# A change to a kernel

A Trainium2 kernel in Tile for eight cores. Each change is traced through the code before it is run; then its result is given, and at the end why.

## The inputs

From the reference program:

~~~python
D_MODEL = 1024
BATCH = 1
SEQ = 512
DEPTH = 1
EPS = 1e-6
SSM_EXPAND = 2
D_INNER = SSM_EXPAND * D_MODEL
SSM_HEAD_DIM = 64
N_SSM_HEADS = D_INNER // SSM_HEAD_DIM
N_SSM_GROUPS = 4
D_STATE = 128
SSM_CONV = 4
SSM_CHUNK = 128
CONV_DIM = D_INNER + 2 * N_SSM_GROUPS * D_STATE
D_SC = D_MODEL
SC_CONV = 3
N_ATT_HEADS = 16
ATT_HEAD_DIM = 64
ATT_V_DIM = 64
Q_LORA = 384
KV_LORA = 256
N_IDX_HEADS = 8
D_IDX = 64
TOPK_MAX = 256
Q_BLOCK = 128
ATT_SCALE = ATT_HEAD_DIM ** -0.5
IDX_SCALE = (N_IDX_HEADS * D_IDX) ** -0.5
N_EXPERT_GROUPS = 4
EXPERTS_PER_GROUP = 4
N_EXPERTS = N_EXPERT_GROUPS * EXPERTS_PER_GROUP
D_EXPERT = 512
TOP_K_EXPERTS = 2
SPLIT_SIZES = (D_INNER, CONV_DIM, N_SSM_HEADS,
               D_SC, D_SC, D_SC,
               Q_LORA, KV_LORA, D_IDX, N_IDX_HEADS,
               D_MODEL, D_MODEL, D_MODEL)
SPLIT_POINTS = tuple(int(v) for v in np.cumsum(SPLIT_SIZES)[:-1])
N_IN = int(sum(SPLIT_SIZES))
F32 = jnp.float32
~~~

The reference program's inputs, by name, type and shape, before any split over the cores:

~~~text
x: bfloat16 [1, 512, 1024]
norm1_g: bfloat16 [1, 1024]
w_in: bfloat16 [1, 1024, 12008]
ssm_conv_w: bfloat16 [1, 4, 3072]
ssm_conv_b: bfloat16 [1, 3072]
ssm_dt_bias: bfloat16 [1, 32]
ssm_a_log: bfloat16 [1, 32]
ssm_d: bfloat16 [1, 32]
ssm_norm_g: bfloat16 [1, 2048]
ssm_w_out: bfloat16 [1, 2048, 1024]
sc_conv_w: bfloat16 [1, 3, 1024]
sc_w_out: bfloat16 [1, 1024, 1024]
att_q_norm_g: bfloat16 [1, 384]
att_kv_norm_g: bfloat16 [1, 256]
idx_k_norm_g: bfloat16 [1, 64]
att_w_uq: bfloat16 [1, 384, 16, 64]
idx_w_q: bfloat16 [1, 384, 8, 64]
att_w_uk: bfloat16 [1, 16, 64, 256]
att_w_uv: bfloat16 [1, 16, 256, 64]
att_w_out: bfloat16 [1, 1024, 1024]
mix_w_out: bfloat16 [1, 1024, 1024]
norm2_g: bfloat16 [1, 1024]
moe_w_group: bfloat16 [1, 1024, 4]
moe_b_group: bfloat16 [1, 4]
moe_w_expert: bfloat16 [1, 1024, 16]
moe_b_expert: bfloat16 [1, 16]
moe_w_gate: bfloat16 [1, 16, 1024, 512]
moe_w_up: bfloat16 [1, 16, 1024, 512]
moe_w_down: bfloat16 [1, 16, 512, 1024]
final_norm_g: bfloat16 [1024]
~~~

## The kernel

This version passes the check below. Parts that the changes do not touch are left out, as marked.

~~~python
from concourse import mybir
import concourse.bass as bass
from concourse.masks import make_identity
AF = mybir.ActivationFunctionType
ALU = mybir.AluOpType
AX = mybir.AxisListType
bf = mybir.dt.bfloat16
f16 = mybir.dt.float16
f32 = mybir.dt.float32
G = [list(range(8))]
ALL = ("core_a", "core_b", "hbm")
EPS = 1e-6
DBG = None
def input_shard_spec():
    return {
        "sc_conv_w": (None, None, ALL),
        "ssm_d": (None, ALL),
        "moe_w_gate": (None, ALL, None, None),
        "moe_w_up": (None, ALL, None, None),
        "moe_w_down": (None, ALL, None, None),
    }
def kernel(tc, ins, outs):
# ... lines 23 to 25 left out
    V, S, P, T, D = nc.vector, nc.scalar, nc.gpsimd, nc.tensor, nc.sync
    W = ins["w_in"]
    def dbg(name, ap):
        if DBG is None:
            return
        t = nc.dram_tensor(name, list(ap.shape), ap.dtype)
        DBG[name] = 1
        D.dma_start(out=t[tuple(slice(None) for _ in ap.shape)], in_=ap)
    def exchange(dst, src, **kw):
        with tc.collective(replica_groups=G, shared_outs=[dst], sems=1) as cc:
            (recv,) = cc.sems
            inc = cc.remote_dma_broadcast_einops(dst, src, remote_sem=recv, **kw)
            cc.wait_inc(recv, inc, acquire=[dst])
    with tc.sbuf_pool(name="ov", bufs=1) as ov, tc.sbuf_pool(name="sb", bufs=1) as pool, \
            tc.sbuf_pool(name="wk", bufs=2) as wk, tc.psum_pool(name="ps", bufs=4) as pp, tc.manual_schedule(engines={mybir.EngineType.SP, mybir.EngineType.Pool}):
        def psum(tag, dt=f32, n=512):
            return pp.tile([128, n], dt, name="ps_" + tag, tag=tag, bufs=dict(p=3, l=2, t=2, o=1)[tag])
        def psa(dt=f32, n=512, tag="p"):
            return psum(tag, dt, n)
        def psb(dt=f32, n=512):
            return psum("l", dt, n)
        def sb(shape, dt, name, tag=None):
            if isinstance(tag, int):
                return ov.tile(shape, dt, name=name, offset=tag)
            return pool.tile(shape, dt, name=name, tag=tag or name)
        def tmpf(shape=(128, 512), dt=f32):
            return wk.tile(list(shape), dt, name="tmpf", tag="tmpf", bufs=6)
        def after(dma, ins):
            tc.add_manual_dep(dma.ins, ins.ins.name, mybir.DependencyInfo(
                mybir.DependencyClass.Sync, mybir.DependencyReason.DATA), reason="bulk load behind an exchange")
# ... lines 56 to 65 left out
        def wcols(t, at, off, n, step):
            return D.dma_start(out=t[:, :, at:at + n],
                        in_=W[0, :, bass.ds(step + off, n)].rearrange("(k p) n -> p k n", p=128))
# ... lines 69 to 78 left out
        D.dma_start(out=gkv[hi, 352:384], in_=ins["ssm_a_log"][0:1, :].to_broadcast([64, 32]))
        id32 = sb([128, 128], f32, "id32")
        make_identity(nc, id32[:])
        prm = sb([39, 128], bf, "prm")
        cw = ins["ssm_conv_w"]
# ... lines 84 to 89 left out
        id16 = sb([128, 128], f16, "id16")
        V.tensor_copy(id16[:], id32[:])
        mhalf = sb([128, 1], f32, "mhalf")
        V.memset(mhalf[:], -0.5)
# ... lines 94 to 97 left out
        def rstd(dst, ss, inv, n, np_=slice(0, 128)):
            V.tensor_scalar(out=dst, in0=ss, scalar1=inv, scalar2=EPS, op0=ALU.mult, op1=ALU.add)
            P.tensor_tensor(out=dst, in0=dst, in1=mhalf[np_].to_broadcast([np_.stop - np_.start, n]), op=ALU.pow)
        junk = tmpf([128, 1024], f16)
        sso = sb([64, 1], f32, "sso")
        S.activation(junk[0:64], x_own[:], AF.Square, accum_out=sso[:])
        rso = sb([64, 1], f32, "rso")
        rstd(rso[:], sso[:], 1.0 / 1024, 1, slice(0, 64))
# ... lines 106 to 122 left out
        def send(n, dst, src, **kw):
            inc = cc.remote_dma_broadcast_einops(dst, src, remote_sem=cc.sems[n], **kw)
            cc.wait_inc(cc.sems[n], inc, acquire=[dst])
# ... lines 126 to 141 left out
        for hl in range(2):
            for k in range(8):
                lt = hoT[:, hl, k, :]
                kw = dict(start=(i == 0), stop=(i == 15), skip_group_check=True)
                T.matmul(pl[0:64, 0:384], lt, wlat[:, k, 0:384], **kw)
                T.matmul(pl[64:128, 0:360], lt, wlat[:, k, 384:744], **kw)
                T.matmul(pl[0:64, 384:392], lt, wlat[:, k, 704:712], start=False, stop=(i == 15), skip_group_check=True)
                i += 1
        iota = sb([128, 128], f16, "iota")
        ssl = sb([128, 3], f32, "ssl")
        rsl = sb([128, 3], f32, "rsl")
        for j, (ps_, a, n) in enumerate(((hi, 256, 64), (hi, 0, 256), (lo, 0, 384))):
            junk = tmpf([128, 1024], f16)
            S.activation(junk[ps_, 0:n], pl[ps_, a:a + n], AF.Square, scale=float(n) ** -0.5, accum_out=ssl[ps_, j:j + 1])
        for ps_, a, b in ((hi, 0, 2), (lo, 2, 3)):
            rstd(rsl[ps_, a:b], ssl[ps_, a:b], 1.0, b - a, ps_)
        P.affine_select(out=cmask[64:128, :], in_=cmask[64:128, :], compare_op=ALU.is_ge, fill=-1e30, base=192,
                        pattern=[[-1, 704]], channel_multiplier=1)
        P.affine_select(out=cmask[0:64, :], in_=cmask[0:64, :], compare_op=ALU.is_ge, fill=-1e30, base=448,
                        pattern=[[-1, 704]], channel_multiplier=1)
        tri = sb([128, 128], f32, "tri")
        P.affine_select(out=tri[:], in_=ones32[:], compare_op=ALU.is_ge, fill=0.0, base=0,
                        pattern=[[1, 128]], channel_multiplier=-1)
        P.iota(iota[:], pattern=[[1, 128]], base=-1024, channel_multiplier=0, allow_small_or_imprecise_dtypes=True)
        dtx = sb([128, 3, 32], f32, "dtx")
        V.tensor_tensor(out=dtx[hi, 0], in0=pl[hi, 328:360], in1=gkv[hi, 320:352], op=ALU.add)
        V.tensor_scalar(out=dtx[hi, 1], in0=dtx[hi, 0], scalar1=-1.0, scalar2=None, op0=ALU.mult)
        V.tensor_tensor(out=dtx[hi, 1], in0=dtx[hi, 1], in1=dtx[hi, 0], op=ALU.min)
        widx = sb([128, 8], f32, "widx")
        V.tensor_scalar(out=widx[hi], in0=pl[hi, 320:328], scalar1=512.0 ** -0.5, scalar2=None, op0=ALU.mult)
        V.tensor_scalar(out=widx[lo], in0=pl[lo, 384:392], scalar1=512.0 ** -0.5, scalar2=None, op0=ALU.mult)
        S.activation(dtx[hi, 2], gkv[hi, 352:384], AF.Exp)
        S.activation(dtx[hi, 1], dtx[hi, 1], AF.Exp)
        knf = sb([128, 64], f32, "knf")
        V.scalar_tensor_tensor(out=knf[hi], in0=pl[hi, 256:320], scalar=rsl[hi, 0:1], in1=gkv[hi, 256:320],
                               op0=ALU.mult, op1=ALU.mult)
        kst = sb([128, 2, 2, 64], f16, "kst")
        V.tensor_copy(kst[hi, 0], knf[hi].unsqueeze(1).to_broadcast([64, 2, 64]))
        V.tensor_tensor(out=kst[hi, 1], in0=knf[hi].unsqueeze(1).to_broadcast([64, 2, 64]), in1=kst[hi, 0], op=ALU.subtract)
        kvf = tmpf([128, 256])
        V.scalar_tensor_tensor(out=kvf[hi], in0=pl[hi, 0:256], scalar=rsl[hi, 1:2], in1=gkv[hi, 0:256],
                               op0=ALU.mult, op1=ALU.mult)
        kvs = tmpf([128, 2, 256], f16)
        V.tensor_copy(kvs[hi, 0, :], kvf[hi])
        V.tensor_tensor(out=kvs[hi, 1, :], in0=kvf[hi], in1=kvs[hi, 0, :], op=ALU.subtract)
# ... lines 187 to 195 left out
        send(2, kvA[:], kvT[:], repeat="R p a f -> S p R a f")
        cqf = tmpf([64, 384])
        V.scalar_tensor_tensor(out=cqf[:], in0=pl[lo, 0:384], scalar=rsl[lo, 2:3], in1=gq[:], op0=ALU.mult, op1=ALU.mult)
        cqs = tmpf([64, 2, 384], f16)
        V.tensor_copy(cqs[:, 0, :], cqf[:])
        V.tensor_tensor(out=cqs[:, 1, :], in0=cqf[:], in1=cqs[:, 0, :], op=ALU.subtract)
# ... lines 202 to 209 left out
        dd = sb([128, 2, 32], f32, "dd")
        V.scalar_tensor_tensor(out=dd[hi, 0], in0=dtx[hi, 0], scalar=0.0, in1=dtx[hi, 1], op0=ALU.max, op1=ALU.add)
        V.scalar_tensor_tensor(out=dd[hi, 1], in0=dd[hi, 0], scalar=-1.0, in1=dtx[hi, 2], op0=ALU.mult, op1=ALU.mult)
        S.activation(dtx[hi, 2], gkv[hi, 352:384], AF.Exp)
        pt = psum("t", f32, 64)
        T.transpose(pt[0:64, 0:64], dd[hi].rearrange("p a b -> p (a b)"), id32[hi, 64:128])
        ddT = sb([64, 64], f32, "ddT")
        gate_dd = V.tensor_copy(ddT[:], pt[0:64, 0:64])
        send(3, ddA[:], ddT[:], repeat="R p f -> S p R f")
        coll.__exit__(None, None, None)
        after(wcols(wS, 256, 4096, 128, (pid // 2) * 128), gate_h)
        wuq = sb([128, 3, 1024], bf, "wuq", 14976)
        after(D.dma_start(out=wuq[:], in_=ins["att_w_uq"][0].rearrange("(k p) h d -> p k (h d)", p=128)), gate_kv)
# ... lines 223 to 247 left out
        def wfull(src, n, name, at):
            t = sb([128, n, 1024], bf, name, at)
            for j in range(0, n, 2):
                D.dma_start(out=t[:, j:j + 2, :],
                            in_=ins[src][0, j * 128:(j + 2) * 128, :].rearrange("(k p) n -> p k n", p=128))
            return t
        def proj(wt, off):
            ps = psum("p")
            i = 0
            for hl in range(2):
                for k in range(8):
                    T.matmul(ps[:], wt[:, k, off:off + 128], hA[:, :, hl, k, :], start=(i == 0), stop=(i == 15))
                    i += 1
            return ps
        def conv_silu(ps, taps, bias, dst):
            u = tmpf()
            S.activation(u[:], ps[:], AF.Identity, scale=hpar[:, taps[3]:taps[3] + 1], bias=hpar[:, bias:bias + 1])
            yield
            for j in range(1, 4):
                V.scalar_tensor_tensor(out=u[:, j:512], in0=ps[:, 0:512 - j], scalar=hpar[:, taps[3 - j]:taps[3 - j] + 1],
                                       in1=u[:, j:512], op0=ALU.mult, op1=ALU.add)
                yield
            th = tmpf()
            S.activation(th[:], u[:], AF.Tanh)
            yield
            V.scalar_tensor_tensor(out=dst, in0=th[:], scalar=1.0, in1=u[:], op0=ALU.add, op1=ALU.mult)
            yield
        def chain(*gens):
            for g in gens:
                yield from g
        def run(g, n=None):
            while n is None or n > 0:
                try:
                    next(g)
                except StopIteration:
                    return
                n = None if n is None else n - 1
        xsT = sb([128, 2, 512], f32, "xsT", 135168)
        BT = sb([128, 512], f32, "BT")
        CT = sb([128, 512], f32, "CT")
        ps_x0 = proj(wS, 0)
        pt = psum("t", bf, 40)
        idb = sb([128, 128], bf, "idb")
        V.tensor_copy(idb[:], id32[:])
        T.transpose(pt[:, 0:39], prm[:], idb[0:39, 0:39])
        par = sb([128, 39], f32, "par")
        V.tensor_copy(par[:], pt[:, 0:39])
        hpar = sb([128, 20], f32, "hpar")
        V.tensor_scalar(out=hpar[:], in0=par[:, 0:20], scalar1=0.5, scalar2=None, op0=ALU.mult)
        cv0 = conv_silu(ps_x0, [0, 2, 4, 6], 16, xsT[:, 0, :])
        run(cv0, 2)
        pqi = psum("l")
        for h in range(8):
            i = 0
            for hl in range(2):
                for k in range(3):
                    for b0 in (0, 64):
                        T.matmul(pqi[b0:b0 + 64, h * 64:(h + 1) * 64], wqi[:, k, h * 64:(h + 1) * 64],
                                 cqT[:, hl, k, :], start=(i == 0), stop=(i == 5), skip_group_check=True)
                    i += 1
        stk = sb([128, 8, 64], f16, "stk")
        stkf = stk[:].rearrange("p a b -> p (a b)")
        S.activation(stkf, pqi[:], AF.Copy)
        V.tensor_tensor(out=stkf[64:128], in0=pqi[64:128, :], in1=stkf[64:128], op=ALU.subtract)
        run(cv0, 1)
        score = sb([128, 256], f32, "score")
        V.tensor_copy(score[:], cmask[:, bass.ds(448 - pid * 64, 256)])
        ps_x1 = proj(wS, 128)
        def dots(hp):
            pd = psum("l")
            for j in range(2):
                h = hp * 2 + j
                for idx in range(2):
                    for half in range(2):
                        T.matmul(pd[half * 64:half * 64 + 64, j * 256:(j + 1) * 256], stk[:, h, :],
                                 kvA[:, half * 4:half * 4 + 4, idx, :], start=(idx == 0), stop=(idx == 1),
                                 skip_group_check=True)
            rl = tmpf()
            S.activation(rl[:], pd[:], AF.Relu)
            for j in range(2):
                h = hp * 2 + j
                V.scalar_tensor_tensor(out=score[:], in0=rl[:, j * 256:(j + 1) * 256], scalar=widx[:, h:h + 1],
                                       in1=score[:], op0=ALU.mult, op1=ALU.add)
        for hp in range(4):
            dots(hp)
            if hp < 2:
                run(cv0, 1)
        dbg("d_score", score[:])
        run(cv0)
        cv1 = conv_silu(ps_x1, [1, 3, 5, 7], 17, xsT[:, 1, :])
        top = sb([128, 128], f32, "top")
        work = sb([128, 256], f32, "work")
        def topk():
            cur = score
            for r in range(16):
                V.max(out=top[:, r * 8:(r + 1) * 8], in_=cur[:])
                yield
                if r < 15:
                    V.match_replace(out=work[:], in_to_replace=top[:, r * 8:(r + 1) * 8], in_values=cur[:], imm_value=-3e38)
                    cur = work
                    yield
        tk_gen = topk()
        def weave(a, b):
            for _ in b:
                run(a, 1)
        def att_q():
            pqT = psum("l")
            for m in range(8):
                i = 0
                for hl in range(2):
                    for k in range(3):
                        T.matmul(pqT[:, m * 64:(m + 1) * 64], wuq[:, k, m * 128:(m + 1) * 128], cqT[:, hl, k, :],
                                 start=(i == 0), stop=(i == 5))
                        i += 1
            S.activation(qsf[:, 0], pqT[:], AF.Copy)
            yield
            V.tensor_tensor(out=qsf[:, 1], in0=pqT[:], in1=qsf[:, 0], op=ALU.subtract)
            yield
        qs = sb([128, 2, 8, 64], f16, "qs", "T2a")
        qsf = qs[:].rearrange("p a b c -> p a (b c)")
        ql = sb([128, 2, 2, 8, 2, 64], f16, "ql", 90112)
        def q_lat(rt, par_):
            pl_ = psum("l")
            b0 = par_ * 64
            for hp in range(8):
                for hl in range(2):
                    T.matmul(pl_[:, hp * 64:(hp + 1) * 64], wuk[b0:b0 + 64, hp, rt * 128:(rt + 1) * 128],
                             qs[b0:b0 + 64, hl, hp, :], start=(hl == 0), stop=(hl == 1))
            plv = pl_[:].rearrange("p (a b) -> p a b", a=8)
            S.activation(ql[:, rt, 0, :, par_, :], plv, AF.Copy)
            yield
            V.tensor_tensor(out=ql[:, rt, 1, :, par_, :], in0=plv, in1=ql[:, rt, 0, :, par_, :], op=ALU.subtract)
            yield
        idd = sb([64, 8], f32, "idd")
        ddk = sb([128, 4, 8], f32, "ddk")
        cs = sb([128, 4, 4], f32, "cs")
        cend = sb([128, 4, 4], f32, "cend")
        dte = sb([128, 4, 4], f32, "dte")
        dend = sb([128, 4, 4], f32, "dend")
        def dt_part():
            V.tensor_copy(idd[:, 0:4], id32[0:64, bass.ds(pid * 4, 4)])
            V.tensor_copy(idd[:, 4:8], id32[0:64, bass.ds(pid * 4 + 32, 4)])
            yield
            ps = psum("t", f32, 64)
            for c in range(4):
                T.matmul(ps[:, c * 8:c * 8 + 8], ddA[:, 2 * c:2 * c + 2, :].rearrange("p a b -> p (a b)"), idd[:],
                         start=True, stop=True)
            V.tensor_copy(ddk[:].rearrange("p a b -> p (a b)"), ps[:, 0:32])
            yield
            ps = psum("t", f32, 64)
            T.matmul(ps[:, 0:16], tri[:], ddk[:, :, 4:8], start=True, stop=True)
            T.matmul(ps[:, 16:32], ones32[:], ddk[:, :, 4:8], start=True, stop=True)
            V.tensor_copy(cs[:].rearrange("p a b -> p (a b)"), ps[:, 0:16])
            V.tensor_copy(cend[:].rearrange("p a b -> p (a b)"), ps[:, 16:32])
            yield
            V.tensor_tensor(out=dte[:], in0=cend[:], in1=cs[:], op=ALU.subtract)
            S.activation(dte[:], dte[:], AF.Exp)
            S.activation(dend[:], cend[:], AF.Exp)
            yield
        zs = sb([128, 2, 512], f32, "zs", 139264)
        def zpart(j, ps):
            th = tmpf()
            S.activation(th[:], ps[:], AF.Tanh, scale=0.5)
            yield
            V.scalar_tensor_tensor(out=zs[:, j, :], in0=th[:], scalar=1.0, in1=ps[:], op0=ALU.add, op1=ALU.mult)
            yield
        kvt = sb([128, 2, 4, 256], f16, "kvt", 153600)
        def kv_tok():
            for hl in range(2):
                pt = psum("t", f16, 1024)
                for kt in range(4):
                    for rt in range(2):
                        for b in range(2):
                            T.transpose(pt[b * 64:b * 64 + 64, kt * 256 + rt * 128:kt * 256 + rt * 128 + 128],
                                        kvA[:, 2 * kt + b, 2 + 2 * hl + rt, :], id16[:])
                S.activation(kvt[:, hl].rearrange("p a b -> p (a b)"), pt[:], AF.Copy)
                yield
        ps_B = proj(wS, 256)
        weave(tk_gen, cv1)
        run(tk_gen, 2)
        aq = att_q()
        run(aq, 1)
        ps_C = proj(wS, 384)
        weave(tk_gen, chain(aq, conv_silu(ps_B, [8, 9, 10, 11], 18, BT[:])))
        run(tk_gen, 2)
        ql00, ql01, ql10, ql11 = q_lat(0, 0), q_lat(0, 1), q_lat(1, 0), q_lat(1, 1)
        run(ql00, 1)
        run(ql01, 1)
        ps_z = proj(wS, 512)
        weave(tk_gen, chain(ql00, ql01, conv_silu(ps_C, [12, 13, 14, 15], 19, CT[:])))
        run(tk_gen, 2)
        run(ql10, 1)
        run(ql11, 1)
        ps_z1 = proj(wS, 640)
        wao = wfull("att_w_out", 8, "wao", 49152)
        weave(tk_gen, chain(ql10, ql11, zpart(0, ps_z)))
        wso = wfull("ssm_w_out", 16, "wso", 0)
        run(tk_gen, 3)
        dtp = dt_part()
        run(dtp, 2)
        ps_s0 = proj(wX, 0)
        weave(tk_gen, chain(zpart(1, ps_z1), dtp))
        for _ in kv_tok():
            pass
        ps_s1 = proj(wX, 128)
        run(tk_gen)
        scc = tmpf()
        S.activation(scc[:], ps_s0[:], AF.Copy)
        vp = sb([128, 514], f32, "vp")
        V.memset(vp[:, 0:2], 0.0)
        id232 = sb([128, 2, 2, 64], f32, "id232")
        V.tensor_copy(id232[:], id32[:].rearrange("p (a t) -> p a t", a=2).unsqueeze(2).to_broadcast([128, 2, 2, 64]))
        id216 = sb([128, 2, 2, 64], f16, "id216")
        V.tensor_copy(id216[:], id232[:])
        def selw(idn, a):
            return (id232 if idn is id32 else id216)[:, a].rearrange("p a b -> p (a b)")
        pt = psum("t")
        for a in range(2):
            T.matmul(pt[:, a * 128:(a + 1) * 128], selw(id32, a), top[:], start=True, stop=True)
        ps_s2 = proj(wX, 256)
        tab = tmpf([128, 256])
        V.tensor_copy(tab[:], pt[:, 0:256])
        cand = sb([128, 129], f32, "cand")
        V.tensor_tensor(out=cand[:, 0:127], in0=tab[:, 0:127], in1=tab[:, 254:127:-1], op=ALU.min)
        V.tensor_copy(cand[:, 127:128], tab[:, 127:128])
        V.tensor_copy(cand[:, 128:129], tab[:, 255:256])
        thr = sb([128, 1], f32, "thr")
        V.tensor_reduce(out=thr[:], in_=cand[:], axis=AX.X, op=ALU.max)
        V.tensor_scalar(out=thr[:], in0=thr[:], scalar1=-1e29, scalar2=None, op0=ALU.max)
        sel = sb([128, 256], f16, "sel")
        V.tensor_scalar(out=sel[:], in0=score[:], scalar1=thr[:, 0:1], scalar2=None, op0=ALU.is_ge)
        V.tensor_tensor(out=vp[:, 2:514], in0=scc[:], in1=ps_s1[:], op=ALU.mult)
        pm = psum("l")
        for a in range(2):
            T.matmul(pm[:, a * 256:(a + 1) * 256], selw(id16, a), sel[:], start=True, stop=True)
        mneg = sb([128, 512], f32, "mneg", "T2a")
        V.tensor_scalar(out=mneg[:], in0=pm[:], scalar1=1e30, scalar2=-1e30, op0=ALU.mult, op1=ALU.add)
        dbg("d_mneg", mneg[:])
        ygs = sb([128, 8, 2, 64], f32, "ygs", 122880)
        ygA = sb([128, 8, 2, 64], f32, "ygA", 129024)
        us = sb([128, 8, 4, 64], f32, "us", 106496)
        uA = sb([128, 8, 4, 64], f32, "uA", 114688)
        def side():
            xdt = sb([128, 4, 4, 64], f32, "xdt", 114688)
            xde = sb([128, 4, 4, 64], f32, "xde", 143360)
            st = sb([128, 3, 4, 64], f32, "st", 118784)
            for c2 in range(2):
                pt = psum("p")
                for c in range(2 * c2, 2 * c2 + 2):
                    for j in range(2):
                        T.transpose(pt[:, (c % 2) * 256 + j * 128:(c % 2) * 256 + j * 128 + 128],
                                    xsT[:, j, c * 128:(c + 1) * 128], id32[:])
                for c in range(2 * c2, 2 * c2 + 2):
                    V.tensor_tensor(out=xdt[:, c], in0=pt[:, (c % 2) * 256:(c % 2) * 256 + 256].rearrange("p (h d) -> p h d", h=4),
                                    in1=ddk[:, c, 0:4].unsqueeze(2).to_broadcast([128, 4, 64]), op=ALU.mult)
                yield
            P.tensor_tensor(out=xde[:, 0:3], in0=xdt[:, 0:3],
                            in1=dte[:, 0:3, :].unsqueeze(3).to_broadcast([128, 3, 4, 64]), op=ALU.mult)
            Bk = sb([128, 3, 128], f32, "Bk", 126976)
            pt = psum("p")
            for c in range(3):
                T.transpose(pt[:, c * 128:(c + 1) * 128], BT[:, c * 128:(c + 1) * 128], id32[:])
            S.activation(Bk[:].rearrange("p a b -> p (a b)"), pt[:, 0:384], AF.Copy)
            yield
            cbm = sb([128, 4, 128], f32, "cbm")
            ps = psum("p")
            for c in range(4):
                T.matmul(ps[:, c * 128:(c + 1) * 128], BT[:, c * 128:(c + 1) * 128], CT[:, c * 128:(c + 1) * 128],
                         start=True, stop=True)
            V.tensor_tensor(out=cbm[:], in0=ps[:].rearrange("p (a b) -> p a b", a=4),
                            in1=tri[:].unsqueeze(1).to_broadcast([128, 4, 128]), op=ALU.mult)
            yield
            vc = tmpf()
            S.activation(vc[:], vp[:, 2:514], AF.Copy, scale=par[:, 22:23])
            for j in range(2):
                V.scalar_tensor_tensor(out=vc[:], in0=vp[:, j:j + 512], scalar=par[:, 20 + j:21 + j], in1=vc[:],
                                       op0=ALU.mult, op1=ALU.add)
            V.tensor_tensor(out=us[:, :, 0, :], in0=vc[:].rearrange("p (s t) -> p s t", s=8),
                            in1=ps_s2[:].rearrange("p (s t) -> p s t", s=8), op=ALU.mult)
            yield
            for c in range(3):
                ps = psum("p", f32, 256)
                T.matmul(ps[:, 0:256], Bk[:, c, :], xde[:, c].rearrange("p a b -> p (a b)"), start=True, stop=True)
                psv = ps[:, 0:256].rearrange("p (a b) -> p a b", a=4)
                if c == 0:
                    V.tensor_copy(st[:, 0], psv)
                else:
                    V.tensor_tensor(out=st[:, c], in0=st[:, c - 1],
                                    in1=dend[:, c, :].unsqueeze(2).to_broadcast([128, 4, 64]), op=ALU.mult)
                    V.tensor_tensor(out=st[:, c], in0=st[:, c], in1=psv, op=ALU.add)
            yield
            def decay(h):
                dec = ov.tile([128, 512], f32, name="dec%d" % h, offset=81920 + (h % 2) * 4096)
                Cd = ov.tile([128, 512], f32, name="Cd%d" % h, offset=81920 + (h % 2) * 4096 + 2048)
                ps = psum("p")
                for c in range(4):
                    T.matmul(ps[:, c * 128:(c + 1) * 128], ddk[:, c, 4 + h:5 + h].to_broadcast([128, 128]), tri[:],
                             start=True, stop=True)
                for c in range(4):
                    V.tensor_scalar(out=dec[:, c * 128:(c + 1) * 128], in0=ps[:, c * 128:(c + 1) * 128],
                                    scalar1=cs[:, c, h:h + 1], scalar2=0.0, op0=ALU.subtract, op1=ALU.min)
                S.activation(dec[:], dec[:], AF.Exp)
                P.tensor_tensor(out=dec[:], in0=dec[:], in1=cbm[:].rearrange("p a b -> p (a b)"), op=ALU.mult)
                S.activation(Cd[:], ps[:], AF.Exp)
                P.tensor_tensor(out=Cd[:], in0=Cd[:], in1=CT[:], op=ALU.mult)
                return dec, Cd
            for j in range(2):
                dcs = []
                for h2 in range(2):
                    dcs.append(decay(2 * j + h2))
                    yield
                    ps = proj(wX, 384 + (2 * j + h2) * 128) if 2 * j + h2 < 3 else None
                    if ps is not None:
                        S.activation(us[:, :, 1 + 2 * j + h2, :], ps[:].rearrange("p (s t) -> p s t", s=8), AF.Tanh, scale=0.5)
                    yield
                ps = psum("p")
                for c in range(4):
                    cs_ = slice(c * 128, (c + 1) * 128)
                    for h2 in range(2):
                        T.matmul(ps[h2 * 64:h2 * 64 + 64, cs_], xdt[:, c, 2 * j + h2, :], dcs[h2][0][:, cs_],
                                 start=True, stop=(c == 0), skip_group_check=True)
                    if c > 0:
                        for h2 in range(2):
                            T.matmul(ps[h2 * 64:h2 * 64 + 64, cs_], st[:, c - 1, 2 * j + h2, :], dcs[h2][1][:, cs_],
                                     start=False, stop=True, skip_group_check=True)
                yt = tmpf()
                V.scalar_tensor_tensor(out=yt[:], in0=xsT[:, j, :], scalar=dskip[:, j:j + 1], in1=ps[:],
                                       op0=ALU.mult, op1=ALU.add)
                V.scalar_tensor_tensor(out=ygs[:, :, j, :], in0=yt[:].rearrange("p (s t) -> p s t", s=8), scalar=0.5,
                                       in1=zs[:, j, :].rearrange("p (s t) -> p s t", s=8), op0=ALU.mult, op1=ALU.mult)
                yield
            exchange(ygA[:], ygs[:], rearrange="R p S a f -> S p R a f")
            exchange(uA[:], us[:], rearrange="R p S a f -> S p R a f")
            wco = wfull("sc_w_out", 8, "wco", 32768)
            yield
            yield
            ygf = ygA[:].rearrange("p r a t -> p (r a) t")
# ... lines 585 to 587 left out
            for g in range(4):
                for k in range(4):
                    T.matmul(pg[0:64, g:g + 1], sq[:, g * 4 + k, :], ones32[:, 0:1], start=(k == 0), stop=(k == 3),
                             skip_group_check=True)
            ssg = sb([64, 4], f32, "ssg")
            V.tensor_scalar(out=ssg[:], in0=pg[0:64, 0:4], scalar1=1.0 / 512, scalar2=EPS, op0=ALU.mult, op1=ALU.add)
            P.tensor_tensor(out=ssg[:], in0=ssg[:], in1=mhalf[0:64].to_broadcast([64, 4]), op=ALU.pow)
            ygn = sb([128, 16, 64], f32, "ygn", 135168)
            P.tensor_tensor(out=ygn[:], in0=ygf, in1=par[:, 23:39].unsqueeze(2).to_broadcast([128, 16, 64]), op=ALU.mult)
            yield
            dg = sb([64, 4, 64], f32, "dg")
            V.tensor_tensor(out=dg[:], in0=id32[0:64, 0:64].unsqueeze(1).to_broadcast([64, 4, 64]),
                            in1=ssg[:].unsqueeze(2).to_broadcast([64, 4, 64]), op=ALU.mult)
            pg = psum("p", f32, 256)
            T.matmul(pg[:, 0:256], ones32[0:64, :], dg[:].rearrange("p a b -> p (a b)"), start=True, stop=True)
            V.tensor_tensor(out=ygn[:].rearrange("p (g k) t -> p g k t", g=4), in0=ygn[:].rearrange("p (g k) t -> p g k t", g=4),
                            in1=pg[:, 0:256].rearrange("p (g t) -> p g t", g=4).unsqueeze(2).to_broadcast([128, 4, 4, 64]), op=ALU.mult)
# ... lines 605 to 610 left out
            V.scalar_tensor_tensor(out=mg[:], in0=uA[:, :, 1, :], scalar=1.0, in1=psY[:].rearrange("p (a t) -> p a t", a=8),
                                   op0=ALU.add, op1=ALU.mult)
            u2 = split(uA[:, :, 0, :], "u2", 110592)
            yield
            psU = psum("p")
            for _ in outproj(wco, lambda hl, k: u2[:, hl, k, :], 8, psU):
                yield
            tmp = tmpf([128, 8, 64])
            V.scalar_tensor_tensor(out=tmp[:], in0=uA[:, :, 2, :], scalar=1.0, in1=psU[:].rearrange("p (a t) -> p a t", a=8),
                                   op0=ALU.add, op1=ALU.mult)
            V.tensor_tensor(out=mg[:], in0=mg[:], in1=tmp[:], op=ALU.add)
            yield
        def split(src, name, tag):
            t = sb([128, 2] + list(src.shape[1:]), f16, name, tag)
            S.activation(t[:, 0], src, AF.Copy)
            V.tensor_tensor(out=t[:, 1], in0=src, in1=t[:, 0], op=ALU.subtract)
            return t
        def outproj(w, rhs, n, ps):
            for dt in range(8):
                i = 0
                for hl in range(2):
                    for k in range(n):
                        T.matmul(ps[:, dt * 64:(dt + 1) * 64], w[:, k, dt * 128:(dt + 1) * 128], rhs(hl, k),
                                 start=(i == 0), stop=(i == 2 * n - 1), skip_group_check=True)
                        i += 1
                if dt % 2:
                    yield
        mg = sb([128, 8, 64], f32, "mg", "x_own")
        po = psum("o")
        def attention():
            def logits(hp):
                pl = psum("l")
                i = 0
                for rt in range(2):
                    for (a, b) in ((0, 0), (0, 1), (1, 0)):
                        T.matmul(pl[:], ql[:, rt, a, hp].rearrange("p a b -> p (a b)"), kvA[:, :, 2 + 2 * b + rt, :],
                                 start=(i == 0), stop=(i == 5))
                        i += 1
                lg = tmpf()
                V.scalar_tensor_tensor(out=lg[:], in0=pl[:], scalar=0.125, in1=mneg[:], op0=ALU.mult, op1=ALU.add)
                mx = wk.tile([128, 1], f32, name="mx", tag="mx", bufs=2)
                V.tensor_reduce(out=mx[:], in_=lg[:], axis=AX.X, op=ALU.max, negate=True)
                sm = wk.tile([128, 1], f32, name="sm", tag="sm", bufs=2)
                S.activation(lg[:], lg[:], AF.Exp, bias=mx[:, 0:1], accum_out=sm[:])
                return lg, sm
            def probs(lg, sm):
                V.reciprocal(sm[:], sm[:])
                pr = wk.tile([128, 2, 512], f16, name="pr", tag="pr", bufs=2)
                S.activation(pr[:, 0], lg[:], AF.Copy, scale=sm[:, 0:1])
                V.scalar_tensor_tensor(out=pr[:, 1], in0=lg[:], scalar=sm[:, 0:1], in1=pr[:, 0], op0=ALU.mult, op1=ALU.subtract)
                return pr
            pend = logits(0)
            yield
            for hp in range(8):
# ... lines 665 to 668 left out
                if hp % 2 == 0:
                    pT = ov.tile([128, 2, 4, 256], f16, name="pT%d" % hp, offset=98304 + (hp // 2 % 2) * 4096)
# ... lines 671 to 677 left out
                if hp % 2 == 1:
                    ps = psum("t")
                    for rt in range(2):
                        i = 0
                        for (a, b) in ((0, 0), (0, 1), (1, 0)):
                            for kt in range(4):
                                T.matmul(ps[:, rt * 256:rt * 256 + 256], kvt[:, a, kt, rt::2], pT[:, b, kt, :],
                                         start=(i == 0), stop=(i == 11), skip_group_check=True)
                                i += 1
                    psv = ps[:].rearrange("p (r n) -> p r n", r=2)
                    ol = tmpf([128, 2, 2, 256], f16)
                    S.activation(ol[:, 0], psv, AF.Copy)
                    V.tensor_tensor(out=ol[:, 1], in0=psv, in1=ol[:, 0], op=ALU.subtract)
                    yield
                    for h in range(hp * 2 - 2, hp * 2 + 2):
                        pa, c = h % 2, (h % 4) * 64
                        i = 0
                        for hl in range(2):
                            for rt in range(2):
                                T.matmul(po[pa * 64:pa * 64 + 64, (h // 2) * 64:(h // 2) * 64 + 64], wuv[:, h, rt, :],
                                         ol[:, hl, rt, c:c + 64], start=(i == 0), stop=(i == 3), skip_group_check=True)
                                i += 1
                    yield
        att = attention()
        sd = side()
        run(att, 1)
        while True:
            n = object()
            a = next(sd, n)
# ... lines 707 to 712 left out
        run(outproj(wao, lambda hl, k: oT[:, hl, k * 64:(k + 1) * 64], 8, psO))
        tmp2 = tmpf([128, 8, 64])
        V.scalar_tensor_tensor(out=tmp2[:], in0=uA[:, :, 3, :], scalar=1.0, in1=psO[:].rearrange("p (a t) -> p a t", a=8),
                               op0=ALU.add, op1=ALU.mult)
        V.tensor_tensor(out=mg[:], in0=mg[:], in1=tmp2[:], op=ALU.add)
        mgs = sb([128, 2, 8, 64], f16, "mgs", 106496)
        V.tensor_scalar(out=mgs[:, 0], in0=mg[:], scalar1=0.5, scalar2=None, op0=ALU.mult)
        V.scalar_tensor_tensor(out=mgs[:, 1], in0=mg[:], scalar=0.5, in1=mgs[:, 0], op0=ALU.mult, op1=ALU.subtract)
        wgu = sb([128, 2, 2, 8, 512], bf, "wgu", 0)
# ... lines 722 to 728 left out
        for r in range(8):
            for hl in range(2):
                for dh in range(2):
                    T.matmul(px[dh * 64:dh * 64 + 64, :], mgs[:, hl, r, :], wmx[:, r, dh * 512:(dh + 1) * 512],
                             start=(i == 0), stop=(i == 15), skip_group_check=True)
                i += 1
        x2 = sb([128, 512], f32, "x2", 98304)
        V.tensor_tensor(out=x2[:], in0=x2own[:], in1=px[:], op=ALU.add)
        dbg("d_x2", x2[:])
        def rownorm(src, name):
            ss = sb([128, 1], f32, "ss" + name)
            junk = tmpf([128, 1024], f16)
            S.activation(junk[:, 0:512], src, AF.Square, accum_out=ss[:])
            ps = psa(f32, 4)
            for a in range(2):
                T.matmul(ps[:, 0:1], selw(id32, a), ss[:], start=(a == 0), stop=(a == 1))
            rs = sb([128, 1], f32, "rs" + name)
            V.tensor_copy(rs[:], ps[:, 0:1])
            rstd(rs[:], rs[:], 1.0 / 1024, 1)
            return rs
        rs2 = rownorm(x2[:], "2")
        h2 = sb([128, 512], f32, "h2", "CT")
        V.scalar_tensor_tensor(out=h2[:], in0=x2[:], scalar=rs2[:, 0:1], in1=g2[:], op0=ALU.mult, op1=ALU.mult)
        h2s = sb([128, 2, 512], f16, "h2s", "cbm")
        V.tensor_copy(h2s[:, 0, :], h2[:])
        V.tensor_tensor(out=h2s[:, 1, :], in0=h2[:], in1=h2s[:, 0, :], op=ALU.subtract)
# ... lines 755 to 768 left out
        for hl in range(2):
            for j in range(4):
                for dh in range(2):
                    for b0 in (0, 64):
                        T.matmul(ps[b0:b0 + 64, 0:20], h2T[:, hl, j, dh, :], wr[:, dh * 4 + j, :],
                                 start=(i == 0), stop=(i == 15), skip_group_check=True)
                    i += 1
        lr = sb([128, 20], f32, "lr")
        V.tensor_tensor(out=lr[:], in0=ps[:, 0:20], in1=br[:], op=ALU.add)
        ngm = sb([128, 1], f32, "ngm")
        V.tensor_reduce(out=ngm[:], in_=lr[:, 0:4], axis=AX.X, op=ALU.max, negate=True)
        ge = sb([128, 4], f32, "ge")
        gs = sb([128, 1], f32, "gs")
        S.activation(ge[:], lr[:, 0:4], AF.Exp, bias=ngm[:, 0:1], accum_out=gs[:])
        goff = sb([128, 4], f32, "goff")
        V.tensor_scalar(out=goff[:], in0=lr[:, 0:4], scalar1=ngm[:, 0:1], scalar2=0.0, op0=ALU.add, op1=ALU.is_ge)
        V.tensor_scalar(out=goff[:], in0=goff[:], scalar1=1e30, scalar2=-1e30, op0=ALU.mult, op1=ALU.add)
        el = sb([128, 16], f32, "el")
        V.tensor_tensor(out=el[:].rearrange("p (a b) -> p a b", a=4),
                        in0=lr[:, 4:20].rearrange("p (a b) -> p a b", a=4),
                        in1=goff[:].unsqueeze(2).to_broadcast([128, 4, 4]), op=ALU.add)
        t8 = sb([128, 8], f32, "t8")
        V.max(out=t8[:], in_=el[:])
        nm1 = sb([128, 1], f32, "nm1")
        V.tensor_scalar(out=nm1[:], in0=t8[:, 0:1], scalar1=-1.0, scalar2=None, op0=ALU.mult)
        ee = sb([128, 16], f32, "ee")
        S.activation(ee[:], el[:], AF.Exp, bias=nm1[:, 0:1])
        e2 = sb([128, 1], f32, "e2")
        S.activation(e2[:], t8[:, 1:2], AF.Exp, bias=nm1[:, 0:1])
        V.tensor_scalar(out=e2[:], in0=e2[:], scalar1=1.0, scalar2=gs[:, 0:1], op0=ALU.add, op1=ALU.mult)
        V.reciprocal(e2[:], e2[:])
        V.tensor_scalar(out=ee[:], in0=ee[:], scalar1=e2[:, 0:1], scalar2=None, op0=ALU.mult)
        comb = sb([128, 16], f32, "comb")
        V.scalar_tensor_tensor(out=comb[:], in0=el[:], scalar=t8[:, 1:2], in1=ee[:], op0=ALU.is_ge, op1=ALU.mult)
        dbg("d_comb", comb[0:64, :])
        inc_ = mcc.remote_dma_broadcast_einops(cA[:], comb[:], remote_sem=mcc.sems[1], repeat="R p f -> S p R f")
        mcc.wait_inc(mcc.sems[1], inc_, acquire=[cA[:]])
        mcoll.__exit__(None, None, None)
        tris = sb([64, 2, 64], f32, "tris")
        V.tensor_tensor(out=tris[:], in0=tri[0:64, 0:64].unsqueeze(1).to_broadcast([64, 2, 64]),
                        in1=id32[0:64, 0:64].unsqueeze(1).to_broadcast([64, 2, 64]), op=ALU.subtract)
        c2 = sb([128, 2, 8], f32, "c2")
        V.tensor_copy(c2[:], cA[:, :, bass.ds(pid * 2, 2)].rearrange("p r e -> p e r"))
        m2 = sb([128, 2, 8], f32, "m2")
        V.tensor_scalar(out=m2[:], in0=c2[:], scalar1=0.0, scalar2=None, op0=ALU.is_gt)
        ps = psum("t", f32, 32)
        T.matmul(ps[:, 0:16], tris[:].rearrange("p a b -> p (a b)"), m2[0:64].rearrange("p a b -> p (a b)"), start=True, stop=True)
        T.matmul(ps[:, 16:32], ones32[0:64, :], m2[0:64].rearrange("p a b -> p (a b)"), start=True, stop=True)
        pre = sb([128, 2, 2, 8], f32, "pre")
        V.tensor_copy(pre[:].rearrange("p a b c -> p (a b c)"), ps[:, 0:32])
# ... lines 819 to 821 left out
        for e in range(2):
            V.tensor_tensor_scan(out=inc[:, e], data0=pre[:, 1, e], data1=pre[:, 1, e], initial=0.0, op0=ALU.add, op1=ALU.bypass)
        slot = sb([128, 2, 8], f32, "slot")
        V.tensor_tensor(out=slot[:], in0=inc[:], in1=pre[:, 1], op=ALU.subtract)
        V.tensor_tensor(out=slot[:], in0=slot[:], in1=pre[:, 0], op=ALU.add)
        V.scalar_tensor_tensor(out=slot[:], in0=m2[:], scalar=-1024.0, in1=slot[:], op0=ALU.mult, op1=ALU.add)
        cnt = sb([1, 1], mybir.dt.int32, "cnt")
        V.tensor_tensor(out=cnt[:], in0=inc[0:1, 0, 7:8], in1=inc[0:1, 1, 7:8], op=ALU.max)
# ... lines 830 to 836 left out
        def experts(p):
            if p:
                V.tensor_scalar(out=slot[:], in0=slot[:], scalar1=-128.0, scalar2=None, op0=ALU.add)
            for r in range(8):
                for e in range(2):
                    V.tensor_scalar(out=oh[:, r, e, :], in0=iota[:], scalar1=slot[:, e, r:r + 1], scalar2=None, op0=ALU.is_equal)
            pgs = [psum(t) for t in ("p", "p", "l", "l")]
            for r in range(8):
                for j in range(4):
                    for dh in range(2):
                        k = dh * 4 + j
                        T.matmul(pgs[k // 2][:, (k % 2) * 256:(k % 2) * 256 + 256], h2A[dh * 64:dh * 64 + 64, r, j * 128:(j + 1) * 128],
                                 oh[dh * 64:dh * 64 + 64, r].rearrange("p a b -> p (a b)"), start=(r == 0 and k % 2 == 0), stop=(r == 7),
                                 skip_group_check=True)
            for q in range(4):
                dst = gT[:, 2 * q:2 * q + 2].rearrange("p a b c -> p (a b c)")
# ... lines 853 to 857 left out
            for e in range(2):
                for r in range(8):
                    T.transpose(pt[:, e * 512 + r * 64:e * 512 + r * 64 + 64], oh[0:64, r, e, :], id16[0:64, 0:64])
            pc = psum("t", f32, 2)
            for e in range(2):
                for r in range(8):
                    T.matmul(pc[:, e:e + 1], oh[0:64, r, e, :], c16[0:64, e, r:r + 1], start=(r == 0), stop=(r == 7))
            V.tensor_copy(gts[:], pc[:, 0:2])
            S.activation(ohT[:].rearrange("p a b -> p (a b)"), pt[:], AF.Copy)
            for e in range(2):
                pg = psum("p")
                pu = psum("p")
                for i, pd in enumerate((pg, pu)):
                    for m in range(4):
                        for k in range(8):
                            T.matmul(pd[:, m * 128:(m + 1) * 128], wgu[:, i, e, k, m * 128:(m + 1) * 128], gT[:, k, e, :],
                                     start=(k == 0), stop=(k == 7))
                s1 = tmpf()
                S.activation(s1[:], pg[:], AF.Silu)
                V.tensor_tensor(out=hid[:, e].rearrange("p a b -> p (a b)"), in0=s1[:], in1=pu[:], op=ALU.mult)
            for e in range(2):
                for h in range(2):
# ... lines 880 to 883 left out
                    if h:
                        V.tensor_scalar(out=dst, in0=ps[:], scalar1=gts[:, e:e + 1], scalar2=None, op0=ALU.mult)
                    else:
                        S.activation(dst, ps[:], AF.Copy, scale=gts[:, e:e + 1])
            for dt in range(8):
# ... lines 889 to 893 left out
                if p:
                    V.tensor_tensor(out=dst, in0=dst, in1=src, op=ALU.add)
                elif dt % 2:
                    S.activation(dst, src, AF.Copy)
# ... lines 898 to 907 left out
        for dh in range(2):
            for j in range(4):
                for r in range(8):
                    T.matmul(px[dh * 64:dh * 64 + 64, j * 128:(j + 1) * 128], moA[:, r, dh * 4 + j, :], idb[:],
                             start=(r == 0), stop=(r == 7), skip_group_check=True)
        x3 = sb([128, 512], f32, "x3", 126976)
        V.tensor_tensor(out=x3[:], in0=x2[:], in1=px[:], op=ALU.add)
        rs3 = rownorm(x3[:], "3")
        yo = sb([128, 512], bf, "yo", "T1")
        V.scalar_tensor_tensor(out=yo[:], in0=x3[:], scalar=rs3[:, 0:1], in1=gf[:], op0=ALU.mult, op1=ALU.mult)
# ... lines 918 to 923 left out
~~~

## The check

Each version is built for the chip and then run in the instruction-level simulator with its race detector on. The run must end, and the outputs must be finite and agree with the reference within bounds. A version can fail by a data race, a semaphore race, a deadlock, NaN or inf, wrong values, a read of memory that it has not written, or a refusal by the build. The simulator fills memory that was never written with NaN and refuses most reads of bytes that still belong to an earlier tile. Tile gives a tile its slot at its first write; tiles of one tag take their slots in the order in which the code first writes them, while other ready work may be reordered; a deadlock over slots is found when the kernel is built. The race detector takes semaphore waits and drains, with what follows from them, as order. Queue order serves between TensorE's matmuls and transposes, except in the row-tile case below; on another engine it does not order a compute instruction's write after an earlier compute instruction's read, whatever the distance. It also counts as data races, when nothing orders them, two engines on one PSUM bank and 32-partition quadrant, reads included; two matmuls from different row tiles of one tiling mode into one bank and quadrant; and two Pool instructions in which different Q7 cores both read or both write the same 16 partitions, the cores being counted from each operand's start partition. A wait on an engine's compute instruction covers its earlier compute instructions. Most reads of SBUF or PSUM bytes last written under another tensor's name are refused, padding included.

## Change 1, to the kernel above

~~~diff
--- before.py
+++ after.py
@@ -457,6 +457,9 @@
         V.memset(vp[:, 0:2], 0.0)
         id232 = sb([128, 2, 2, 64], f32, "id232")
         V.tensor_copy(id232[:], id32[:].rearrange("p (a t) -> p a t", a=2).unsqueeze(2).to_broadcast([128, 2, 2, 64]))
+        idsh = sb([128, 128], f32, "idsh")
+        V.memset(idsh[:], 0.0)
+        V.tensor_copy(idsh[:, 64:128], id32[:, 0:64])
         id216 = sb([128, 2, 2, 64], f16, "id216")
         V.tensor_copy(id216[:], id232[:])
         def selw(idn, a):
@@ -474,9 +477,23 @@
         thr = sb([128, 1], f32, "thr")
         V.tensor_reduce(out=thr[:], in_=cand[:], axis=AX.X, op=ALU.max)
         V.tensor_scalar(out=thr[:], in0=thr[:], scalar1=-1e29, scalar2=None, op0=ALU.max)
+        ctr = sb([128, 2], f32, "ctr")
+        gt = tmpf([128, 256])
+        V.tensor_scalar(out=gt[:], in0=score[:], scalar1=thr[:, 0:1], scalar2=0.0, op0=ALU.is_gt, op1=ALU.add, accum_out=ctr[:, 0:1])
+        eq = tmpf([128, 256])
+        V.tensor_scalar(out=eq[:], in0=score[:], scalar1=thr[:, 0:1], scalar2=0.0, op0=ALU.is_equal, op1=ALU.add, accum_out=ctr[:, 1:2])
+        pc = psum("t", f32, 2)
+        for a in range(2):
+            T.matmul(pc[:, 0:1], selw(id32, a), ctr[:, 0:1], start=(a == 0), stop=False)
+        T.matmul(pc[:, 0:1], idsh[:], ctr[:, 1:2], start=False, stop=True)
+        pos = tmpf([128, 256])
+        V.tensor_tensor_scan(out=pos[:], data0=eq[:], data1=eq[:], initial=0.0, op0=ALU.add, op1=ALU.bypass)
+        base = sb([128, 1], f32, "base")
+        V.tensor_copy(base[:], pc[:, 0:1])
+        V.tensor_scalar(out=pos[:], in0=pos[:], scalar1=base[:, 0:1], scalar2=128.0, op0=ALU.add, op1=ALU.is_le)
+        V.tensor_tensor(out=eq[:], in0=eq[:], in1=pos[:], op=ALU.mult)
         sel = sb([128, 256], f16, "sel")
-        V.tensor_scalar(out=sel[:], in0=score[:], scalar1=thr[:, 0:1], scalar2=None, op0=ALU.is_ge)
-        V.tensor_tensor(out=vp[:, 2:514], in0=scc[:], in1=ps_s1[:], op=ALU.mult)
+        V.tensor_tensor(out=sel[:], in0=eq[:], in1=gt[:], op=ALU.add)
         pm = psum("l")
         for a in range(2):
             T.matmul(pm[:, a * 256:(a + 1) * 256], selw(id16, a), sel[:], start=True, stop=True)
~~~

### Trace

1. The diff in order.
 - Hunk 1: a new SBUF tile `idsh` [128, 128] f32 in pool `sb` under its own tag; a memset over all of it, then a copy of `id32[:, 0:64]` into columns 64:128.
 - Hunk 2a: `ctr` [128, 2] f32; `gt`, `eq` and `pos`, each [128, 256] f32, from the `tmpf` tag (6 slots); `base` [128, 1] f32; `pc` from PSUM tag "t" (2 slots).
 - Hunk 2b: three matmuls into `pc[:, 0:1]`, two against `selw(id32, a)` and one against `idsh`.
 - Hunk 2c: a scan over `eq` into `pos`, a copy of `pc` to `base`, a compare against 128, a product and a sum into `sel` (f16).
 - Hunk 2d: two lines removed: the `is_ge` that wrote `sel`, and `V.tensor_tensor(out=vp[:, 2:514], in0=scc[:], in1=ps_s1[:], op=ALU.mult)`.

2. `idsh`. The memset writes all 512 bytes of each partition and the copy overwrites the upper 256. Both run on VectorE and overlap, so Tile records a write-after-write dependency and places the wait. `id32` was built at the start by `make_identity` and is read by many earlier lines. Element [k, m] is 1 for m = k + 64 with k in 0..63, else 0. All bytes are written before the matmul reads them.

3. `ctr`. Do both columns have a writer before the matmuls? The first `tensor_scalar` writes `gt` and, through `accum_out=ctr[:, 0:1]`, the count of keys above `thr`. The second writes `eq` and `ctr[:, 1:2]`. Operands are SBUF f32, with `thr[:, 0:1]` a pointer scalar on the same start partition. The Trainium skill's page on DVE scalar operands says integer arithmetic in the fp32 ALU is exact below 2^24, and counts of at most 256 stay far below. Both columns are filled.

4. `pc` accumulation. Trip a = 0 has start=True, a = 1 has start=False, and the `idsh` matmul has start=False, stop=True. All three write column 0 of one bank, all with K = 128 and M = 128, so there is a single row tile and TensorE order serves. The first clears the has_written bits and overwrites; the next two add, as the Trainium skill's PSUM page states for a matmul without `first_mm`. Only column 0 is read, by `V.tensor_copy(base[:], pc[:, 0:1])`. The group is sound.

5. The values in `pc`. `selw(id32, a)` is 1 at [k, (r, t)] where k = a*64 + t, so the two matmuls give every row (r, t) the sum ctr[t, 0] + ctr[64 + t, 0]: the count above threshold over both key halves. `idsh` adds ctr[t, 1] to row 64 + t only, the ties in the lower half, and nothing to rows 0..63. This is the number of keys preceding each row's own ties.

6. Is 128 the right limit? `cand` pairs `tab[:, 0:127]` with `tab[:, 254:127:-1]`. Entry 0 is min(A0, B126), entry 63 is min(A63, B63), entry 126 is min(A126, B0); each covers 1+127, 64+64, 127+1 elements, 128 in all. Entries 127 and 128 are A127 and B127. The maximum is the 128th largest of the union, so `is_le` 128 on base plus inclusive tie rank keeps exactly 128. Where `thr` is clamped to -1e29, masked scores near -1e30 are neither above nor equal, so the old selection is kept.

7. `tmpf` slots. The tiles in write order here are `scc`, `tab`, `gt`, `eq`, `pos`. `tab` has its last reads in `cand`, before `gt`. `scc` now has no printed reader. At most `gt`, `eq` and `pos` are live together, within six slots. Tag "t" holds `pt`, read into `tab` first, and `pc`, read into `base`. No slot cycle appears.

8. `pos` and `sel`. The scan reads `eq` as both inputs, and the in-place compare, product and sum follow on VectorE with Tile-tracked dependencies. Both SBUF inputs start at partition 0, so the quadrant hang of the VectorE page has no case. `sel` gets 0 or 1 in f16, the same value set as before, before the `pm` matmuls read it. This part closes.

9. The removed `vp` line. Who now writes `vp[:, 2:514]`? The tile is made by `vp = sb([128, 514], f32, "vp")`, and `V.memset(vp[:, 0:2], 0.0)` writes columns 0 and 1 only, 8 of 2056 bytes per partition. The deleted product of `scc` and `ps_s1` was the only printed writer of columns 2 to 513. The added lines write `idsh`, `ctr`, `gt`, `eq`, `pc`, `pos`, `base` and `sel`; none names `vp`.

10. Is `vp` still read? In `side()`: `S.activation(vc[:], vp[:, 2:514], AF.Copy, scale=par[:, 22:23])`, then the taps at j = 0 reading `vp[:, 0:512]` and j = 1 reading `vp[:, 1:513]`. These lines are unchanged. Between the tile's creation and this read, `side()` is printed without a gap; `attention()` has left-out lines, which belong to its softmax and transposes and are not guessed at. On the printed lines the activation reads 512 columns that nothing wrote.

11. Consequence of the read. `vp` has its own tag, so its slot holds no earlier write of `vp`; the bytes are either the simulator's NaN fill or another tile's residue, and both are a read of memory not written. If the read went on, NaN would pass to `vc`, `us[:, :, 0, :]`, the exchange into `uA`, `u2` and the output. `ps_s1` losing its reader only frees its "p" slot early and gives no lock.

12. Weighing. The tie-breaking arithmetic, the `pc` group and the slots hold. The missing `vp` write is met on every schedule, since no order supplies the data. It comes first as an unwritten read at the `vc` activation; NaN in the output would be only its later effect. The forecast is a failure by a read of unwritten memory.

Verdict before the run: it reads memory that it has not written, or goes out of bounds (chance of passing: 3 in 100).

### Result

The version read memory that it had not written, or went out of bounds.

~~~text
concourse.bass_interp.WorkerFailure: Worker process crashed during simulation: 1 (exit code 1), 2 (exit code 1), 3 (exit code 1), 4 (exit code 1), 5 (exit code 1), 6 (exit code 1), 7 (exit code 1), 8 (exit code 1)
Worker 1 raised RuntimeError: Attempt to read data for sbuf tensor vp_941 (id: 94) accessed memory that's uninitialized
(The other workers' errors are in this exception's `raised`, and on stderr.)
~~~

## Trying a fix

Step 9 found the fault: the change deletes the product of `scc` and `ps_s1`, leaving the memset of columns 0 and 1 as the only printed writer of `vp`. The message's `vp_941` is that tile, refused on worker 1. The repair must supply columns 2 to 513 before `side()` reads them.

~~~diff
--- before.py
+++ after.py
@@ -495,4 +495,5 @@
         sel = sb([128, 256], f16, "sel")
         V.tensor_tensor(out=sel[:], in0=eq[:], in1=gt[:], op=ALU.add)
+        V.tensor_tensor(out=vp[:, 2:514], in0=scc[:], in1=ps_s1[:], op=ALU.mult)
         pm = psum("l")
         for a in range(2):
~~~

The product writes the 512 missing columns, and the memset the other 2, so all 514 are written before `side()`. `scc`, `gt`, `eq` and `pos` then hold at most four of six `tmpf` slots, and `ps_s0`, `ps_s1` and `ps_s2` take the three of tag "p", as before the change. No tile is added. The remaining risk is the new selection: its values were never compared, because the run stopped first. Its arithmetic recounts to 128 keys, so a pass is likely. Chance of passing: 91 in 100.

The patched version passed the check.

The run confirms that restoring the product cures the fault: all 514 columns of `vp` are written before `side()` reads them, and the outputs agree within bounds. The patch gives up no part of the tie-breaking, adds no wait beyond what the product's own operands need, and leaves no other printed place to mend. The run does not show whether its inputs hold ties at the threshold, and the patched version was not run on a chip.

## Why change 1 failed

The rule that decides the case is the check's: a version may not read memory that it has not written. Before the change, the product of `scc` and `ps_s1` protected the reads in `side()`, by filling every column that `V.memset(vp[:, 0:2], 0.0)` leaves out.

A chip's result would be wrong too (not run): by the code, `vc` would be built from whatever bytes lie there, then multiplied by `ps_s2` into `us[:, :, 0, :]` and exchanged. The short-convolution branch would be wrong.

The trace in hindsight. Step 9 decided it by asking who writes `vp[:, 2:514]` once the line is gone, and step 10 found the reader. One step leaves a choice open: step 11 says of the bytes "either the simulator's NaN fill or another tile's residue". The message says "uninitialized", which points to the first. The patched version keeps the tie-breaking code and the `pc` group, so the doubts closed in steps 2 to 8 did not fail the check there. The left-out attention lines, set aside in step 10, hid no writer of those columns.

To carry over. When a hunk that rewrites a computation also deletes a neighbouring line with a different destination, look for another writer of that destination before its unchanged readers, and count the bytes the remaining writes cover.
